# A change to a kernel

A Trainium2 kernel in Tile for eight cores. Each change is traced through the code before it is run; then its result is given, and at the end why.

## The inputs

From the reference program:

~~~python
D_MODEL = 1024
BATCH = 1
SEQ = 2048
DEPTH = 1
N_MIXERS = 4
EPS = 1e-6
Q_BLOCK = 128
CHUNK = 64
ML_HEADS = 8
ML_DV = D_MODEL // ML_HEADS
ML_DQK = D_MODEL // (2 * ML_HEADS)
SB_HEADS = 16
SB_DH = D_MODEL // SB_HEADS
FX_HEADS = 16
FX_DH = D_MODEL // FX_HEADS
GLA_HEADS = 4
GLA_DK = D_MODEL // (2 * GLA_HEADS)
GLA_DV = D_MODEL // GLA_HEADS
GLA_RANK = 16
GLA_TAU = 16.0
D_FF = ((8 * D_MODEL + 3 * 256 - 1) // (3 * 256)) * 256
ML_IN = 2 * ML_HEADS * ML_DQK + 2 * ML_HEADS * ML_DV + 2 * ML_HEADS
SB_IN = 3 * SB_HEADS * SB_DH
FX_IN = 4 * FX_HEADS * FX_DH + FX_HEADS
GLA_IN = 2 * GLA_HEADS * GLA_DK + 2 * GLA_HEADS * GLA_DV + GLA_RANK
kernel_name = 'hybrid_mlstm_stickbreak_fox_gla_trunk'
_drawn_inputs = setup_float32
def setup_float32(seed: int = 0) -> dict:
    key = jax.random.key(0)
    keys = jax.random.split(key, 26)
    f32 = jnp.float32
    def nrm(i, shape, scale):
        return jax.random.normal(keys[i], shape, f32) * scale
    n_ml = len(range(0, DEPTH, N_MIXERS))
    n_sb = len(range(1, DEPTH, N_MIXERS))
    n_fx = len(range(2, DEPTH, N_MIXERS))
    n_gla = len(range(3, DEPTH, N_MIXERS))
    d = D_MODEL
    ml_b_if = jnp.concatenate([
        jnp.broadcast_to(nrm(10, (n_ml, ML_HEADS), 0.1), (n_ml, ML_HEADS)),
        jnp.linspace(3.0, 6.0, ML_HEADS, dtype=f32)[None, :] + nrm(11, (n_ml, ML_HEADS), 0.1)], axis=-1)
    return {
        'x': nrm(0, (BATCH, SEQ, d), 1.0),
        'mix_norm_g': 1.0 + nrm(1, (DEPTH, d), 0.05),
        'ffn_norm_g': 1.0 + nrm(2, (DEPTH, d), 0.05),
        'ffn_w_gate': nrm(3, (DEPTH, d, D_FF), d ** -0.5),
        'ffn_w_up': nrm(4, (DEPTH, d, D_FF), d ** -0.5),
        'ffn_w_down': nrm(5, (DEPTH, D_FF, d), D_FF ** -0.5),
        'ml_w_in': nrm(6, (n_ml, d, ML_IN), d ** -0.5),
        'ml_b_if': ml_b_if,
        'ml_norm_g': 1.0 + nrm(7, (n_ml, ML_HEADS * ML_DV), 0.05),
        'ml_w_out': nrm(8, (n_ml, ML_HEADS * ML_DV, d), (ML_HEADS * ML_DV) ** -0.5),
        'sb_w_in': nrm(9, (n_sb, d, SB_IN), d ** -0.5),
        'sb_w_out': nrm(12, (n_sb, SB_HEADS * SB_DH, d), (SB_HEADS * SB_DH) ** -0.5),
        'fx_w_in': nrm(13, (n_fx, d, FX_IN), d ** -0.5),
        'fx_b_f': jnp.linspace(2.0, 5.0, FX_HEADS, dtype=f32)[None, :] + nrm(14, (n_fx, FX_HEADS), 0.1),
        'fx_q_norm_g': 1.0 + nrm(15, (n_fx, FX_DH), 0.05),
        'fx_k_norm_g': 1.0 + nrm(16, (n_fx, FX_DH), 0.05),
        'fx_w_out': nrm(17, (n_fx, FX_HEADS * FX_DH, d), (FX_HEADS * FX_DH) ** -0.5),
        'gla_w_in': nrm(18, (n_gla, d, GLA_IN), d ** -0.5),
        'gla_w_gate_up': nrm(19, (n_gla, GLA_RANK, GLA_HEADS * GLA_DK), GLA_RANK ** -0.5),
        'gla_b_gate': nrm(20, (n_gla, GLA_HEADS * GLA_DK), 0.1),
        'gla_norm_g': 1.0 + nrm(21, (n_gla, GLA_HEADS * GLA_DV), 0.05),
        'gla_w_out': nrm(22, (n_gla, GLA_HEADS * GLA_DV, d), (GLA_HEADS * GLA_DV) ** -0.5),
    }
def setup_float32(seed=0):
    import zlib
    import numpy as np
    out = dict(_drawn_inputs(seed))
    spreads = {}
    factors = {}
    for name, (base, spread) in spreads.items():
        noise = np.random.default_rng([zlib.crc32(name.encode()), seed]).standard_normal(out[name].shape)
        drawn = base * np.exp(spread * noise) if base else spread * noise
        out[name] = jnp.asarray(drawn.astype(out[name].dtype))
    for name, factor in factors.items():
        out[name] = (out[name] * factor).astype(out[name].dtype)
    return out
def setup_inputs():
    return {k: jnp.asarray(v).astype(jnp.bfloat16) for k, v in setup_float32(0).items()}
~~~

## The kernel

This version passes the check below.

~~~python
from contextlib import ExitStack
from itertools import islice
import numpy as np
import ml_dtypes
import concourse.bass as bass
from concourse import mybir
from concourse.libnrt import (
    PhysicalAddress,
    get_dma_mask_from_physical,
    logical_to_physical_core_id,
)
F32 = mybir.dt.float32
BF16 = mybir.dt.bfloat16
I32 = mybir.dt.int32
ACT = mybir.ActivationFunctionType
ALU = mybir.AluOpType
AX = mybir.AxisListType
ET = mybir.EngineType
N_CORES = 8
P = 128
D = 1024
KT = D // P
T = 256
NT = T // P
H = 8
DK = 64
DV = 128
FF = 2816
NF = FF // P
EPS = 1e-6
NEG = -1.0e30
VS = 130
LW = T + N_CORES + 1
HS = 4 * 3.2**2 / DV
NFIRST = 6
def input_shard_spec():
    return {"x": (None, ("core_a", "core_b", "hbm"), None)}
def _consts():
    c = np.zeros((72, H * 128 + 4 * 128), np.float32)
    for part in range(3):
        for h in range(H):
            row = 32 * part + h
            c[row, h * 128 : (h + 1) * 128] = 1.0
            base = H * 128 + (h // 2) * 128 + (h % 2) * 64
            c[row, base : base + 64] = 1.0
    return c.astype(ml_dtypes.bfloat16)
def _rank_masks():
    m = np.zeros((N_CORES, H, 2 * N_CORES), np.float32)
    for r in range(N_CORES):
        m[r, :, :N_CORES] = np.where(np.arange(N_CORES) < r, 0.0, NEG)
        m[r, :, N_CORES:] = np.where(np.arange(N_CORES) < r, 1.0, 0.0)
    return m
def kernel(tc, ins, outs):
    with tc.manual_schedule(engines={ET.PE, ET.Activation, ET.DVE, ET.Pool, ET.SP}):
        _body(tc, ins, outs)
def _body(tc, ins, outs):
    nc = tc.nc
    out = outs[0]
    groups = [list(range(N_CORES))]
    const_d = nc.inline_tensor(_consts(), name="const_tab")
    mask_d = nc.inline_tensor(_rank_masks(), name="rank_tab")
    x_v = ins["x"][0].rearrange("(t p) d -> p t d", p=P)
    w_in = ins["ml_w_in"][0].rearrange("(k p) n -> p k n", p=P)
    w_out = ins["ml_w_out"][0].rearrange("(k p) n -> p k n", p=P)
    w_g = ins["ffn_w_gate"][0].rearrange("(k p) n -> p k n", p=P)
    w_u = ins["ffn_w_up"][0].rearrange("(k p) n -> p k n", p=P)
    w_d = ins["ffn_w_down"][0].rearrange("(k p) n -> p k n", p=P)
    out_v = out[0].rearrange("(r t p) d -> p r t d", p=P, t=NT)
    with (
        tc.tile_pool(name="wts", bufs=12) as wp,
        tc.tile_pool(name="sb", bufs=1) as sb,
        tc.tile_pool(name="sm", bufs=2) as sm,
        tc.tile_pool(name="ps", bufs=1, space=bass.MemoryType.PSUM) as psum,
    ):
        V, S, G_, PE = nc.vector, nc.scalar, nc.gpsimd, nc.tensor
        mm = PE.matmul
        class Ring:
            count = 0
            def __init__(self, banks):
                self.banks, self.i = banks, 0
            def tile(self, shape, dtype, name, tag=None, at=None):
                if at is None:
                    at = self.banks[self.i % len(self.banks)]
                    self.i += 1
                Ring.count += 1
                return psum.tile(shape, dtype, name=name, tag="p%d" % Ring.count, offset=2048 * at)
        ps, pt = Ring(range(6)), Ring((6, 7))
        gn = sb.tile([KT, 2, P], BF16, name="gn")
        G_.dma_start(out=gn[:, 0, :], in_=ins["mix_norm_g"][0].rearrange("(k p) -> k p", p=P))
        idt = sb.tile([P, 128], BF16, name="idt")
        ident = idt[:]
        G_.memset(ident, 1.0)
        G_.affine_select(
            out=ident, in_=ident, pattern=[[1, 128]], compare_op=ALU.is_equal, fill=0.0, base=0, channel_multiplier=-1
        )
        bif = sb.tile([40, 1], BF16, name="bif")
        bsrc = ins["ml_b_if"][0].rearrange("(g h o) -> g h o", g=2, o=1)
        G_.dma_start(out=bif[0:H, :], in_=bsrc[0])
        G_.dma_start(out=bif[32:40, :], in_=bsrc[1])
        gath = sb.tile([H, N_CORES, 2], F32, name="gath")
        recv2 = sb.tile([P, 2, N_CORES, 2, DV + 1], BF16, name="recv2", tag="rh")
        recv = [recv2[:, i] for i in range(2)]
        exch = ExitStack()
        cc = exch.enter_context(
            tc.collective(replica_groups=groups, shared_outs=[gath[:], recv2[:]], sems=3, stream="g")
        )
        S.preload_act_table_set("natural_log_exp_and_others")
        x_sb = sb.tile([P, NT, D], BF16, name="x_sb")
        for c in range(2):
            nc.sync.dma_start(out=x_sb[:, 0, c * 512 : (c + 1) * 512], in_=x_v[:, 0, c * 512 : (c + 1) * 512])
        nc.sync.dma_start(out=x_sb[:, 1, :], in_=x_v[:, 1, :])
        cst = sb.tile([72, H * 128 + 4 * 128], BF16, name="cst")
        wif = sb.tile([P, KT, 16], BF16, name="wif")
        warm = sb.tile([P, 128], BF16, name="warm", tag="PT")
        V.memset(warm[:], 0.5)
        epsc = sb.tile([P, 1], F32, name="epsc")
        V.memset(epsc[:], EPS)
        def walloc(kn, cn):
            return wp.tile([P, kn, cn], BF16, name="w", tag="w")
        def wfill(w, src, k0, c0, parts=1, part=None):
            kn, cn = w.shape[1], w.shape[2]
            step = kn // parts
            for i in range(parts) if part is None else [part]:
                nc.sync.dma_start(
                    out=w[:, i * step : (i + 1) * step, :],
                    in_=src[:, k0 + i * step : k0 + (i + 1) * step, c0 : c0 + cn],
                )
            return w
        wk = wfill(walloc(8, 512), w_in, 0, 512, parts=4, part=0)
        wfill(wk, w_in, 0, 512, parts=4, part=1)
        nc.sync.dma_start(out=wif[:], in_=w_in[:, :, 3072:3088])
        wfill(wk, w_in, 0, 512, parts=4, part=2)
        wfill(wk, w_in, 0, 512, parts=4, part=3)
        nc.sync.dma_start(out=gn[:, 1, :], in_=ins["ffn_norm_g"][0].rearrange("(k p) -> k p", p=P))
        wv = [walloc(8, 512), walloc(8, 512)]
        for part in range(2):
            wfill(wv[0], w_in, 0, 1024, parts=4, part=part)
        wfill(wv[0], w_in, 0, 1024, parts=2, part=1)
        wfill(wv[1], w_in, 0, 1536)
        pid = nc.sync.partition_id()
        rmask = sb.tile([H, 2 * N_CORES], F32, name="rmask")
        nc.sync.dma_start(out=rmask[:], in_=mask_d[bass.ds(pid, 1), :, :].rearrange("a h c -> (a h) c"))
        sel = lambda h: cst[0:72, h * 128 : (h + 1) * 128]
        selp = lambda p: cst[0:72, (H + p) * 128 : (H + p + 1) * 128]
        glT = sb.tile([P, 2, NT, 96], BF16, name="glT")
        G_.memset(glT[:], 0.0)
        rows = sb.tile([64, T], F32, name="rows")
        G_.memset(rows[:], 0.0)
        zer8 = sb.tile([H, N_CORES], F32, name="zer8")
        G_.memset(zer8[:], 0.0)
        id32 = sb.tile([P, 128], F32, name="id32")
        G_.tensor_copy(id32[:], ident)
        bif32 = sb.tile([40, 1], F32, name="bif32")
        G_.tensor_copy(bif32[0:H, :], bif[0:H, :])
        G_.tensor_copy(bif32[32:40, :], bif[32:40, :])
        R3 = sb.tile([96, LW], BF16, name="R3")
        G_.memset(R3[:], 0.0)
        kz = sb.tile([P, H, T], BF16, name="kz", tag="kz")
        G_.memset(kz[:], 0.0)
        vaug = sb.tile([P, NT, H, VS], BF16, name="vaug", tag="vaug")
        G_.memset(vaug[:, :, :, DV : DV + 1], 1.0)
        Cb = sb.tile([P, 4, 2, DV + 1], BF16, name="Cb")
        G_.memset(Cb[:], 0.0)
        gT32 = sb.tile([P, 2 * KT], F32, name="gT32")
        gmix32 = gT32[:, 0:KT]
        gffn32 = gT32[:, KT : 2 * KT]
        pw = ps.tile([P, 128], F32, name="pw", at=6)
        def spin(n):
            for _ in range(n):
                mm(pw[:], warm[:, 0:128], warm[:], start=True, stop=True)
        spin(18)
        MAGIC = float(0x5F3759DF)
        def rsqrt16(dst, src):
            y = sm.tile([P, 1], F32, name="y", tag="n1y")
            a = sm.tile([P, 1], F32, name="a", tag="n1a")
            V.tensor_scalar(y[:].bitcast(I32), src.bitcast(I32), -0.5, MAGIC, ALU.mult, ALU.add)
            for sub, d in ((3.0, y[:]), (12.0, dst)):
                V.scalar_tensor_tensor(a[:], y[:], src, y[:], ALU.mult, ALU.mult)
                V.scalar_tensor_tensor(d, a[:], sub, y[:], ALU.subtract, ALU.mult)
        def rsqrt_cols(dst, src, n):
            y = sm.tile([P, n], F32, name="y", tag="n8y")
            a = sm.tile([P, n], F32, name="a", tag="n8a")
            b = sm.tile([P, n], F32, name="b", tag="n8b")
            V.tensor_scalar(y[:].bitcast(I32), src.bitcast(I32), -0.5, MAGIC - 2.0**31, ALU.mult, ALU.add)
            V.tensor_tensor(a[:], y[:], src, ALU.mult)
            V.tensor_tensor(a[:], a[:], y[:], ALU.mult)
            V.scalar_tensor_tensor(b[:], a[:], 4.2, a[:], ALU.subtract, ALU.mult)
            V.scalar_tensor_tensor(b[:], b[:], 7.0, a[:], ALU.add, ALU.mult)
            V.scalar_tensor_tensor(dst, b[:], 7.0, y[:], ALU.subtract, ALU.mult)
        uT = sb.tile([P, KT, T], BF16, name="uT", tag="uT")
        sq = sm.tile([P, D], BF16, name="sq", tag="sq", bufs=1)
        ss = sm.tile([P, 2], F32, name="ss")
        ssv = sm.tile([P, 2], F32, name="ssv")
        def sq_act(t):
            S.activation(sq[:, 512:], x_sb[:, t, 512:], ACT.Square, accum_out=ss[:, t : t + 1])
        def sq_first(t, eng):
            x, o, acc = x_sb[:, t, 0:512], sq[:, 0:512], ssv[:, t : t + 1]
            if eng is V:
                V.scalar_tensor_tensor(o, x, 1.0 / D, x, ALU.mult, ALU.mult, accum_out=acc)
            else:
                S.activation(o, x, ACT.Square, scale=D**-0.5, accum_out=acc)
        def g_transpose(i, at):
            tg = ps.tile([P, KT], BF16, name="tg", at=at)
            PE.transpose(tg[:], gn[:, i, :], ident[0:KT, 0:KT])
            return tg
        sq_first(0, V)
        sq_act(0)
        for t in range(NT):
            for half in range(2):
                tp = ps.tile([P, 4, P], BF16, name="tp1", tag="mm")
                for j in range(4):
                    k = half * 4 + j
                    PE.transpose(tp[:, j, :], x_sb[:, t, k * P : (k + 1) * P], ident)
                if (t, half) == (0, 0):
                    tg = g_transpose(0, 7)
                    V.tensor_copy(gmix32, tg[:])
                if (t, half) == (1, 1):
                    spin(2)
                nv = 0 if (t, half) == (0, 1) else 4
                step = 2 if (t, half) == (1, 0) else 4
                for j in range(0, nv, step):
                    k0 = half * 4 + j
                    V.tensor_tensor(
                        uT[:, k0 : k0 + step, t * P : (t + 1) * P], tp[:, j : j + step, :],
                        gmix32[:, k0 : k0 + step].unsqueeze(2).broadcast_to([P, step, P]), ALU.mult,
                    )
                for j in range(nv, 4):
                    k = half * 4 + j
                    S.activation(
                        uT[:, k, t * P : (t + 1) * P], tp[:, j, :], ACT.Copy, scale=gmix32[:, k : k + 1]
                    )
        sq_first(1, S)
        sq_act(1)
        ms2 = sm.tile([P, 2], F32, name="ms2")
        V.scalar_tensor_tensor(ms2[:], ss[:], 1.0 / D, ssv[:], ALU.mult, ALU.add)
        lnm = sm.tile([P, 2], F32, name="lnm")
        S.activation(lnm[:], ms2[:], ACT.Ln, bias=epsc[:])
        rs = sb.tile([P, 2], F32, name="rs")
        S.activation(rs[:], lnm[:], ACT.Exp, scale=-0.5)
        rsh = sb.tile([P, 2], F32, name="rsh")
        pre = ps.tile([P, NT, 2, H], F32, name="pre", tag="mm")
        kT = sb.tile([P, 4, T], BF16, name="kT")
        pks = [ps.tile([P, T], F32, name="pk", tag="mm") for p in range(4)]
        gl = ps.tile([72, T], F32, name="gl", tag="mm")
        for t in range(NT):
            for p in range(4):
                for k in range(2):
                    mm(
                        pks[p][:, t * P : (t + 1) * P], wk[:, k, p * P : (p + 1) * P], uT[:, k, t * P : (t + 1) * P],
                        start=(t == 0 and k == 0), stop=False, skip_group_check=True,
                    )
        for kq in range(1, 4):
            for p in range(4):
                if (kq, p) == (1, 1):
                    for t in range(NT):
                        for k in range(KT):
                            mm(
                                pre[:, t].rearrange("p g h -> p (g h)"), uT[:, k, t * P : (t + 1) * P], wif[:, k, :],
                                start=(k == 0), stop=(k == KT - 1),
                            )
                    gl32 = sm.tile([P, NT, 2, H], F32, name="gl32", bufs=1)
                    V.tensor_tensor(
                        gl32[:].rearrange("p t g h -> p t (g h)"), pre[:].rearrange("p t g h -> p t (g h)"),
                        rs[:].unsqueeze(2).broadcast_to([P, NT, 2 * H]), ALU.mult,
                    )
                    lnx = lnm[:].unsqueeze(2).broadcast_to([P, NT, H])
                    V.tensor_copy(glT[:, 0, :, 64:72], lnx)
                    parts = [glT[:, i, :, 0:64].rearrange("p t (g c) -> p t g c", g=2)[:, :, :, 0:H] for i in range(2)]
                    V.tensor_copy(parts[0], gl32[:])
                    V.tensor_tensor(glT[:, 1, :, 64:72], lnx, glT[:, 0, :, 64:72], ALU.subtract)
                    V.tensor_tensor(parts[1], gl32[:], parts[0], ALU.subtract)
                    V.tensor_scalar(rsh[:], rs[:], 0.5, None, ALU.mult)
                if (kq, p) == (2, 2):
                    for t in range(NT):
                        for part in range(2):
                            mm(
                                gl[:, t * P : (t + 1) * P], glT[:, part, t, 0:72], ident,
                                start=(part == 0), stop=(part == 1),
                            )
                for k in (2 * kq, 2 * kq + 1):
                    mm(
                        pks[p][:], wk[:, k, p * P : (p + 1) * P], uT[:, k, :], start=False, stop=(k == KT - 1),
                        skip_group_check=True,
                    )
        abn = sm.tile([40, 2, T], F32, name="abn", bufs=1)
        ab, mn = abn[32:40, 0, :], abn[32:40, 1, :]
        S.activation(ab, gl[32:40, :], ACT.Abs, bias=bif32[32:40, :])
        S.activation(ab, ab, ACT.Exp, scale=-1.0)
        S.activation(ab, ab, ACT.Ln, bias=1.0)
        for p in range(4):
            S.activation(kT[:, p, :], pks[p][:], ACT.Copy, scale=DK**-0.5)
        S.preload_act_table_set("exp_and_others")
        V.tensor_scalar(mn, gl[32:40, :], bif32[32:40, :], 0.0, ALU.add, ALU.min)
        lnr = sb.tile([H, T], F32, name="lnr")
        V.tensor_scalar(lnr[:], gl[64:72, :], -0.5, None, ALU.mult)
        Fc = sb.tile([H, T], F32, name="Fc")
        V.tensor_tensor_scan(Fc[:], mn, ab, 0.0, ALU.add, ALU.subtract)
        a_r = abn[0:H, 0, :]
        V.scalar_tensor_tensor(a_r, gl[0:H, :], bif32[0:H, :], Fc[:], ALU.add, ALU.subtract)
        Ml = sb.tile([H, T], F32, name="Ml")
        V.tensor_tensor_scan(Ml[:], a_r, a_r, NEG, ALU.max, ALU.max)
        gsend = sb.tile([H, 2], F32, name="gsend")
        V.tensor_copy(gsend[:, 0:1], Fc[:, T - 1 : T])
        V.tensor_copy(gsend[:, 1:2], Ml[:, T - 1 : T])
        V.tensor_tensor(rows[0:H, :], a_r, lnr[:], ALU.add)
        nA = sm.tile([H, 1], F32, name="nA")
        V.tensor_scalar(nA[:], Ml[:, T - 1 : T], -1.0, None, ALU.mult)
        inc = cc.remote_dma_broadcast_einops(gath[:], gsend[:], remote_sem=cc.sems[0], repeat="R p f -> S p R f")
        cc.wait_inc(cc.sems[0], inc, acquire=[gath[:]])
        wq = walloc(8, 512)
        wo = [walloc(8, 512), walloc(8, 512)]
        G_.memset(cst[:, 0:1], 0.0)
        nc.sync.dma_start(out=cst[:], in_=const_d[:])
        wfill(wq, w_in, 0, 0)
        wfill(wo[0], w_in, 0, 2048)
        for p in range(4):
            G_.tensor_copy(kz[0:64, 2 * p, :], kT[0:64, p, :])
            G_.tensor_copy(kz[64:128, 2 * p + 1, :], kT[64:128, p, :])
        S.activation(rows[32 : 32 + H, :], rows[0:H, :], ACT.Exp, bias=nA[:])
        aw = sb.tile([P, NT, 64], F32, name="aw")
        kw = sb.tile([P, NT, H, DK], BF16, name="kw")
        class VProj:
            def __init__(self, i, t, at=None):
                self.i, self.t, self.pv = i, t, ps.tile([P, 512], F32, name="pv", at=at)
            def mul(self, ks=range(KT), mid=None, when=4):
                for k in ks:
                    if k == when and mid:
                        mid()
                    mm(
                        self.pv[:], uT[:, k, self.t * P : (self.t + 1) * P], wv[self.i][:, k, :],
                        start=(k == 0), stop=(k == KT - 1),
                    )
            def copy(self, eng=S):
                dst = vaug[:, self.t, 4 * self.i : 4 * self.i + 4, 0:DV]
                src = self.pv[:].rearrange("p (h e) -> p h e", h=4)
                if eng is S:
                    S.activation(dst, src, ACT.Copy, scale=rs[:, self.t : self.t + 1])
                else:
                    V.tensor_scalar(dst, src, rs[:, self.t : self.t + 1], None, ALU.mult)
        def vproj(i, t, at):
            v = VProj(i, t, at)
            v.mul()
            v.copy()
        csend = [sb.tile([P, 2, DV + 1], BF16, name="csend%d" % i) for i in range(2)]
        def states(i):
            for pp in range(2):
                p = 2 * i + pp
                pc = ps.tile([P, 2, DV + 1], F32, name="pc", tag="mm")
                for t in range(NT):
                    mm(
                        pc[:], kw[:, t, 2 * p : 2 * p + 2, :], vaug[:, t, 2 * p : 2 * p + 2, 0 : DV + 1],
                        start=(t == 0), stop=(t == NT - 1),
                    )
                V.tensor_copy(csend[i][0:64, pp, :], pc[0:64, 0, :])
                S.copy(csend[i][64:128, pp, :], pc[64:128, 1, :])
            inc = cc.remote_dma_broadcast_einops(
                recv[i].rearrange("p r a f -> p r (a f)"), csend[i][:].rearrange("p a f -> p (a f)"),
                remote_sem=cc.sems[1 + i], repeat="R p f -> S p R f",
            )
            cc.wait_inc(cc.sems[1 + i], inc, acquire=[recv[i]])
        def aw_cols():
            tpf = ps.tile([P, NT, 64], F32, name="tpf", at=3)
            for t in range(NT):
                PE.transpose(tpf[:, t, :], rows[:, t * P : (t + 1) * P], id32[0:64, 0:64])
            S.copy(aw[:], tpf[:])
        def kw_mid():
            aw_cols()
            for t in range(NT):
                tk = pt.tile([P, 4, P], BF16, name="tk", tag="tp")
                for p in range(4):
                    PE.transpose(tk[:, p, :], kT[:, p, t * P : (t + 1) * P], ident)
                if t == 0:
                    V.tensor_tensor(
                        kw[:, t, :, :],
                        tk[:].rearrange("p a (b d) -> p (a b) d", b=2),
                        aw[:, t, 32 : 32 + H].unsqueeze(2).broadcast_to([P, H, DK]),
                        ALU.mult,
                    )
                    vp0[0].copy()
                for h in range(H if t else 0):
                    S.activation(
                        kw[:, t, h, :], tk[:, h // 2, (h % 2) * DK : (h % 2 + 1) * DK], ACT.Copy,
                        scale=aw[:, t, 32 + h : 33 + h],
                    )
        vp0 = [VProj(0, t) for t in range(NT)]
        for ks in (range(4), range(4, KT)):
            for t in range(NT):
                vp0[t].mul(ks, mid=kw_mid if t else None, when=5)
        vp0[1].copy()
        tg1 = g_transpose(1, 4)
        inclF = sm.tile([H, N_CORES], F32, name="inclF")
        V.tensor_tensor_scan(inclF[:], gath[:, :, 0], zer8[:], 0.0, ALU.add, ALU.add)
        bj = sm.tile([H, N_CORES], F32, name="bj")
        V.tensor_tensor(bj[:], gath[:, :, 1], inclF[:], ALU.subtract)
        prv = sm.tile([H, N_CORES], F32, name="prv")
        pr = sm.tile([H, 1], F32, name="pr")
        V.scalar_tensor_tensor(
            prv[:], gath[:, :, 0], 1.0, rmask[:, N_CORES:], ALU.mult, ALU.mult, accum_out=pr[:]
        )
        V.tensor_tensor(bj[:], bj[:], gath[:, :, 0], ALU.add)
        V.tensor_tensor(bj[:], bj[:], rmask[:, 0:N_CORES], ALU.add)
        mx = sm.tile([H, 1], F32, name="mx")
        V.reduce_max(mx[:], bj[:], AX.X)
        V.tensor_scalar(mx[:], mx[:], 0.0, None, ALU.max)
        X = sb.tile([H, LW], F32, name="X")
        m_in = X[:, T + N_CORES : LW]
        V.tensor_tensor(m_in, pr[:], mx[:], ALU.add)
        V.tensor_scalar(X[:, T : T + N_CORES], bj[:], mx[:], None, ALU.subtract)
        nM = sb.tile([H, T], F32, name="nM")
        V.tensor_scalar(nM[:], Ml[:], m_in, -1.0, ALU.max, ALU.mult)
        V.tensor_tensor(X[:, 0:T], nM[:], lnr[:], ALU.add)
        vproj(1, 0, 2)
        ps.i = 0
        nmx = sb.tile([H, T], F32, name="nmx")
        r1 = sb.tile([H, LW], F32, name="r1")
        V.tensor_copy(R3[0:H, :], X[:])
        V.tensor_tensor(r1[:], X[:], R3[0:H, :], ALU.subtract)
        V.tensor_copy(R3[32 : 32 + H, :], r1[:])
        V.tensor_tensor(r1[:], r1[:], R3[32 : 32 + H, :], ALU.subtract)
        V.tensor_copy(R3[64 : 64 + H, :], r1[:])
        V.tensor_scalar(gffn32, tg1[:], 1.0 / 16.0, None, ALU.mult)
        states(0)
        V.tensor_tensor(nmx[:], nM[:], Fc[:], ALU.subtract)
        V.tensor_scalar(nmx[:], nmx[:], 40.0, 0.5 * float(np.log(HS)), ALU.min, ALU.add)
        ngb = sb.tile([P, D], BF16, name="ngb")
        def wo1_half(i):
            k = slice(4 * i, 4 * i + 4)
            G_.memset(wo[1][:, 4 * i, 0:1], 0.0)
            nc.sync.dma_start(out=wo[1][:, k, :], in_=w_in[:, k, 2560:3072])
        wo1_half(0)
        PT = sb.tile([P, H, T + P], BF16, name="PT", tag="PT")
        wi = sb.tile([P, 4, T], BF16, name="wi", tag="u")
        mcol = sm.tile([P, 4], F32, name="mcol")
        def decay(p, at=None):
            pd = ps.tile([P, 2, T], F32, name="pd", at=at)
            for hh in range(2):
                h = 2 * p + hh
                mm(pd[:, hh, :], sel(h), R3[0:72, 0:T], start=(hh == 0), stop=(hh == 1))
            def exps():
                for hh in range(2):
                    h = 2 * p + hh
                    S.activation(PT[:, h, 0:T], pd[:, hh, :], ACT.Exp, bias=aw[:, 0, h : h + 1])
                    S.activation(PT[:, h, T:], pd[:, hh, P:T], ACT.Exp, bias=aw[:, 1, h : h + 1])
            def wis():
                for hh in range(2):
                    r = slice(64 * hh, 64 * hh + 64)
                    S.activation(wi[r, p, :], pd[r, hh, :], ACT.Exp, bias=mcol[r, p : p + 1])
            return exps, wis
        v11 = VProj(1, 1, 3)
        v11.mul(range(6))
        exps0, wis0 = decay(0, 2)
        exps0()
        v11.mul(range(6, KT))
        v11.copy(V)
        pbg = ps.tile([P, 4, N_CORES + 1], F32, name="pbg", at=7)
        for p in range(4):
            mm(pbg[:, p, :], selp(p), R3[0:72, T:LW], start=True, stop=True)
        V.tensor_copy(mcol[:], pbg[:, :, N_CORES])
        G = sb.tile([P, 4, N_CORES], F32, name="G")
        S.activation(G[:], pbg[:, :, 0:N_CORES], ACT.Exp)
        wis0()
        J = N_CORES - 1
        acc = sb.tile([P, 4, DV + 1], F32, name="acc")
        terms = sb.tile([P, J, DV + 1], F32, name="terms")
        def term(dst, p, j):
            S.activation(dst, recv[p // 2][:, j, p % 2, :], ACT.Copy, scale=G[:, p, j : j + 1])
        def combine(pairs):
            for j in range(1, J - 1):
                for p in pairs:
                    yield lambda p=p, j=j: V.scalar_tensor_tensor(
                        acc[:, p, :], recv[p // 2][:, j, p % 2, :], G[:, p, j : j + 1], acc[:, p, :],
                        ALU.mult, ALU.add,
                    )
            for p in pairs:
                for hh in range(2):
                    r = slice(64 * hh, 64 * hh + 64)
                    yield lambda p=p, hh=hh, r=r: V.scalar_tensor_tensor(
                        Cb[r, p, hh, :], recv[p // 2][r, J - 1, p % 2, :], G[r, p, J - 1 : J], acc[r, p, :],
                        ALU.mult, ALU.add,
                    )
        def combine_pool(p):
            for j in range(1, J - 1):
                yield lambda j=j: G_.tensor_tensor(
                    acc[:, p, :], terms[:, 0, :] if j == 1 else acc[:, p, :], terms[:, j, :], ALU.add
                )
            for hh in range(2):
                r = slice(64 * hh, 64 * hh + 64)
                yield lambda hh=hh, r=r: G_.tensor_tensor(Cb[r, p, hh, :], acc[r, p, :], terms[r, J - 1, :], ALU.add)
        def run(it, n=None):
            for op in it if n is None else islice(it, n):
                op()
        og = sb.tile([P, NT, D], BF16, name="og")
        def oproj(t, i, at=None, mids={}):
            po = ps.tile([P, 512], F32, name="po", at=at)
            for k in range(KT):
                if k in mids:
                    mids[k]()
                mm(po[:], uT[:, k, t * P : (t + 1) * P], wo[i][:, k, :], start=(k == 0), stop=(k == KT - 1))
            return po
        def gate_tanh(t, po):
            th = sm.tile([P, 512], F32, name="th", tag="no", bufs=2)
            S.activation(th[:], po[:], ACT.Tanh, scale=rsh[:, t : t + 1])
            return th
        def gate_mul(t, i, th):
            c = slice(i * 512, (i + 1) * 512)
            V.scalar_tensor_tensor(og[:, t, c], th[:], 1.0, ngb[:, c], ALU.add, ALU.mult)
        def gate_pool(t, i, th):
            c = slice(i * 512, (i + 1) * 512)
            G_.tensor_scalar(th[:], th[:], 1.0, None, ALU.add)
            G_.tensor_tensor(og[:, t, c], th[:], ngb[:, c], ALU.mult)
        def causal(p):
            blk = PT[:, 2 * p : 2 * p + 2, :].rearrange("p h (b c) -> p h b c", c=P)[:, :, 0:3:2, :]
            G_.affine_select(
                out=blk, in_=blk, pattern=[[0, 2], [0, 2], [1, P]], compare_op=ALU.is_ge, fill=0.0, base=0,
                channel_multiplier=-1,
            )
        def scores(p):
            ops = []
            for h in (2 * p, 2 * p + 1):
                psx = px.tile([P, T + P], F32, name="psx")
                mm(psx[:, 0:T], kz[:, h, 0:P], qT[:, p, :], start=True, stop=False)
                mm(psx[:, T:], kz[:, h, P:T], qT[:, p, P:T], start=False, stop=True)
                ops.append(lambda h=h, psx=psx: V.tensor_tensor(PT[:, h, :], psx[:], PT[:, h, :], ALU.mult))
            ops.append(lambda: G_.tensor_tensor(qw[:, p, :], qT[:, p, :], wi[:, p, :], ALU.mult))
            return ops
        qT = sb.tile([P, 4, T], BF16, name="qT")
        qw = sb.tile([P, 4, T], BF16, name="qw")
        def qproj(p, at=None):
            pq = ps.tile([P, T], F32, name="pq", at=at)
            for k in range(KT):
                mm(pq[:], wq[:, k, p * P : (p + 1) * P], uT[:, k, :], start=(k == 0), stop=(k == KT - 1))
            S.copy(qT[:, p, :], pq[:])
        ps.banks, px, ps.i = (2, 0, 1, 3), Ring((4, 5, 6, 7)), 0
        exps1, wis1 = decay(1, 4)
        ps.i = 1
        states(1)
        exch.close()
        wo1_half(1)
        nc.sync.dma_start(out=ngb[:], in_=ins["ml_norm_g"][0:1, :].broadcast_to([P, D]))
        wout = [walloc(8, 512), walloc(8, 512)]
        for i in range(2):
            wfill(wout[i], w_out, 0, 512 * i)
        ff = []
        for f in range(0, 4, 4):
            ff.append((wfill(walloc(8, 4 * P), w_g, 0, f * P), wfill(walloc(8, 4 * P), w_u, 0, f * P)))
        cpool, cdve1, cdve23 = combine_pool(0), combine([1]), combine([2, 3])
        term(acc[:, 1, :], 1, 0)
        for j in range(3):
            term(terms[:, j, :], 0, j)
        run(cdve1)
        exps1()
        wis1()
        for j in range(3, J):
            term(terms[:, j, :], 0, j)
        ps.banks, ps.i = (0, 1, 2, 3), 4
        causal(0)
        run(cpool, 2)
        causal(1)
        run(cpool)
        qproj(0, 3)
        ps.i += 1
        qproj(1)
        enr = sb.tile([H, T], F32, name="enr")
        S.activation(enr[:], nmx[:], ACT.Exp, scale=2.0)
        term(acc[:, 2, :], 2, 0)
        term(acc[:, 3, :], 3, 0)
        run(cdve23)
        po = oproj(0, 0)
        s0 = scores(0)
        th00 = gate_tanh(0, po)
        for f in decay(2):
            f()
        causal(2)
        qproj(2)
        run(s0)
        run(scores(1))
        for f in decay(3):
            f()
        enm = sb.tile([P, NT, H], F32, name="enm")
        tpf = ps.tile([P, NT, H], F32, name="tpf")
        for t in range(NT):
            PE.transpose(tpf[:, t, :], enr[:, t * P : (t + 1) * P], id32[0:H, 0:H])
        S.copy(enm[:], tpf[:])
        causal(3)
        qproj(3)
        S.activation(th00[:], th00[:], ACT.Copy, bias=1.0)
        G_.tensor_tensor(og[:, 0, 0:512], th00[:], ngb[:, 0:512], ALU.mult)
        po = oproj(0, 1, mids={3: lambda: run(scores(2)), 7: lambda: run(scores(3))})
        th01 = gate_tanh(0, po)
        gate_pool(0, 1, th01)
        phs = {}
        sqs = {}
        mss = {}
        for t in range(NT):
            sqs[t] = sm.tile([P, H, DV + 1], F32, name="sqh", tag="sqh", bufs=2)
            mss[t] = sm.tile([P, H], F32, name="ms", tag="ms")
        def pv(t, p, at):
            ph = ps.tile([P, 2, DV + 1], F32, name="ph", at=at)
            phs[t, p] = ph
            for hh in range(2):
                h = 2 * p + hh
                blocks = [(0, 0)] if t == 0 else [(0, P), (1, T)]
                for bi, (s, c) in enumerate(blocks):
                    mm(
                        ph[:, hh, :], PT[:, h, c : c + P], vaug[:, s, h, 0 : DV + 1],
                        start=(hh == 0 and bi == 0), stop=False, skip_group_check=True,
                    )
            mm(
                ph[:], qw[:, p, t * P : (t + 1) * P], Cb[:, p, :, :], start=False, stop=True,
                skip_group_check=True,
            )
            if (t, p) == (1, 3):
                for hh in range(2):
                    S.activation(
                        sqs[t][:, 6 + hh, 0:DV], ph[:, hh, 0:DV], ACT.Square, scale=HS**0.5,
                        accum_out=mss[t][:, 6 + hh : 7 + hh],
                    )
                S.activation(sqs[t][:, 6:8, DV], ph[:, :, DV], ACT.Square, scale=HS**0.5)
            else:
                S.activation(sqs[t][:, 2 * p : 2 * p + 2, :], ph[:], ACT.Square, scale=HS**0.5)
        hgs = {t: sm.tile([P, D], BF16, name="hg", tag="hg", bufs=2) for t in range(NT)}
        scs = {}
        def reduces(t, pairs):
            for p in pairs:
                V.reduce_sum(mss[t][:, 2 * p : 2 * p + 2], sqs[t][:, 2 * p : 2 * p + 2, 0:DV], AX.X)
        def head_scale(t):
            dd = sm.tile([P, H], F32, name="dd")
            V.tensor_tensor(dd[:], sqs[t][:, :, DV], enm[:, t, :], ALU.max)
            V.scalar_tensor_tensor(dd[:], dd[:], EPS * DV, mss[t][:], ALU.mult, ALU.add)
            scs[t] = sm.tile([P, H], F32, name="sc")
            rsqrt_cols(scs[t][:], dd[:], H)
        def applies(t, heads):
            for h in heads:
                V.scalar_tensor_tensor(
                    hgs[t][:, h * DV : (h + 1) * DV], phs[t, h // 2][:, h % 2, 0:DV], scs[t][:, h : h + 1],
                    og[:, t, h * DV : (h + 1) * DV], ALU.mult, ALU.mult,
                )
        def applies_act(t, heads):
            c = slice(heads[0] * DV, (heads[-1] + 1) * DV)
            for h in heads:
                S.activation(
                    hgs[t][:, h * DV : (h + 1) * DV], phs[t, h // 2][:, h % 2, 0:DV], ACT.Copy,
                    scale=scs[t][:, h : h + 1],
                )
            V.tensor_tensor(hgs[t][:, c], hgs[t][:, c], og[:, t, c], ALU.mult)
        h_sb = sb.tile([P, NT, D], F32, name="h_sb")
        u2 = sb.tile([P, NT, D], BF16, name="u2", tag="u")
        u2T = sb.tile([P, KT, T], BF16, name="u2T", tag="uT")
        ss2s = {}
        def hg_transpose(t, banks):
            hgT = sm.tile([P, KT, P], BF16, name="hgT", bufs=2)
            def step(half, copy=V.tensor_copy):
                tp = ps.tile([P, 4, P], BF16, name="tp", at=banks[half])
                for j in range(4):
                    k = half * 4 + j
                    PE.transpose(tp[:, j, :], hgs[t][:, k * P : (k + 1) * P], ident)
                copy(hgT[:, 4 * half : 4 * half + 4, :], tp[:])
            return hgT, step
        def w_out_half(t, hgT, i, at, mid=None, when=4):
            if i == 0:
                ss2s[t] = sm.tile([P, 2], F32, name="ss2")
            py = ps.tile([P, 512], F32, name="py", at=at)
            for k in range(KT):
                if k == when and mid:
                    mid()
                mm(py[:], hgT[:, k, :], wout[i][:, k, :], start=(k == 0), stop=(k == KT - 1))
            return py
        def residual(t, i, py):
            hs = h_sb[:, t, i * 512 : (i + 1) * 512]
            V.tensor_tensor(hs, py[:], x_sb[:, t, i * 512 : (i + 1) * 512], ALU.add)
        def residual_sq(t, i):
            hs = h_sb[:, t, i * 512 : (i + 1) * 512]
            sq2 = sm.tile([P, 512], BF16, name="sq2", tag="sq", bufs=1)
            S.activation(sq2[:], hs, ACT.Square, accum_out=ss2s[t][:, i : i + 1])
        def rms2(t):
            ss2 = ss2s[t]
            sst = sm.tile([P, 2], F32, name="sst")
            V.tensor_scalar(sst[:, 0:1], ss2[:, 0:1], 1.0 / D, EPS, ALU.mult, ALU.add)
            V.scalar_tensor_tensor(sst[:, 1:2], ss2[:, 1:2], 1.0 / D, sst[:, 0:1], ALU.mult, ALU.add)
            rs2 = sm.tile([P, 1], F32, name="rs2")
            rsqrt16(rs2[:], sst[:, 1:2])
            return rs2
        def rms2_apply(t, rs2):
            V.tensor_scalar(u2[:, t, 0:512], h_sb[:, t, 0:512], rs2[:], None, ALU.mult)
            S.activation(u2[:, t, 512:], h_sb[:, t, 512:], ACT.Copy, scale=rs2[:])
        def u2_transpose(t):
            for half in range(2):
                tp = pt.tile([P, 4, P], BF16, name="tp", tag="tp")
                for j in range(4):
                    k = half * 4 + j
                    PE.transpose(tp[:, j, :], u2[:, t, k * P : (k + 1) * P], ident)
                k0 = half * 4
                nv = 4 if half == 0 else 0
                if nv:
                    V.tensor_tensor(
                        u2T[:, k0 : k0 + nv, t * P : (t + 1) * P], tp[:, 0:nv, :],
                        gffn32[:, k0 : k0 + nv].unsqueeze(2).broadcast_to([P, nv, P]), ALU.mult,
                    )
                for j in range(nv, 4):
                    k = half * 4 + j
                    S.activation(
                        u2T[:, k, t * P : (t + 1) * P], tp[:, j, :], ACT.Copy, scale=gffn32[:, k : k + 1]
                    )
        def pv0_late():
            pv(0, 2, 3)
            pv(0, 3, 0)
        pv(0, 1, 2)
        pv(0, 0, 1)
        reduces(0, (1, 0))
        po10 = oproj(1, 0, at=4, mids={4: pv0_late})
        gate_pool(1, 0, gate_tanh(1, po10))
        pv(1, 0, 6)
        pv(1, 1, 7)
        reduces(0, (2, 3))
        head_scale(0)
        applies(0, range(4))
        applies_act(0, range(4, 8))
        reduces(1, (0,))
        po11 = oproj(1, 1, at=5)
        hgT0, tr0 = hg_transpose(0, (1, 3))
        hgT1, tr1 = hg_transpose(1, (1, 3))
        pv(1, 2, 4)
        tr0(0)
        reduces(1, (1,))
        gate_pool(1, 1, gate_tanh(1, po11))
        pv(1, 3, 2)
        tr0(1)
        reduces(1, (2,))
        S.preload_act_table_set("silu_and_others")
        head_scale(1)
        py0 = w_out_half(0, hgT0, 0, 0)
        applies(1, range(4))
        applies_act(1, range(4, 8))
        residual(0, 0, py0)
        py1 = w_out_half(0, hgT0, 1, 5, mid=lambda: tr1(0, S.copy), when=6)
        residual_sq(0, 0)
        residual(0, 1, py1)
        tr1(1)
        residual_sq(0, 1)
        rms2_apply(0, rms2(0))
        pt.banks = (1, 3)
        ps.banks = (0, 2, 4, 5, 6, 7)
        residual(1, 0, w_out_half(1, hgT1, 0, 6))
        py11 = w_out_half(1, hgT1, 1, 7, mid=lambda: u2_transpose(0), when=5)
        residual_sq(1, 0)
        residual(1, 1, py11)
        residual_sq(1, 1)
        hidT = sb.tile([P, NF, T], BF16, name="hidT", tag="rh")
        def ffn(f, c0, cn):
            wg, wu = ff[f // 4]
            j = f % 4
            pg = ps.tile([P, cn], F32, name="pg")
            pu = ps.tile([P, cn], F32, name="pu")
            ks = [range(KT)] if f else [range(4), range(4, KT)]
            for kr in ks:
                for pp, w in ((pg, wg), (pu, wu)):
                    for k in kr:
                        mm(
                            pp[:], w[:, k, j * P : (j + 1) * P], u2T[:, k, c0 : c0 + cn],
                            start=(k == 0), stop=(k == KT - 1),
                        )
            sg = sm.tile([P, T], BF16, name="sg")
            S.activation(sg[:, 0:cn], pg[:], ACT.Silu)
            V.tensor_tensor(hidT[:, f, c0 : c0 + cn], pu[:], sg[:, 0:cn], ALU.mult)
        for f in range(4, NF, 4):
            n = min(4, NF - f)
            ff.append((wfill(walloc(8, n * P), w_g, 0, f * P), wfill(walloc(8, n * P), w_u, 0, f * P)))
        for f in range(NFIRST):
            if f == 1:
                r1s = rms2(1)
            if f == 2:
                rms2_apply(1, r1s)
            if f == NFIRST - 1:
                u2_transpose(1)
            ffn(f, 0, P)
        for f in range(NFIRST):
            ffn(f, P, P)
        for f in range(NFIRST, NF):
            ffn(f, 0, T)
        wd = []
        for f in range(0, NF, 4):
            n = min(4, NF - f)
            wd.append(wfill(walloc(n, D), w_d, f, 0))
        pieces = [
            (0, 0, [512]), (0, 512, [512]), (1, 0, [256]), (1, 256, [256]), (1, 512, [256]), (1, 768, [128, 64, 64]),
        ]
        obs, sends = [], []
        for i, (t, p0, cns) in enumerate(pieces):
            ob = sb.tile([P, sum(cns)], BF16, name="ob%d" % i, tag=("kz", "vaug", "PT", "ob3", "ob4", "ob5")[i])
            obs.append(ob)
            c = 0
            for cn in cns:
                py = ps.tile([P, cn], F32, name="py2", tag="mm")
                c0 = p0 + c
                for f in range(NF):
                    mm(
                        py[:], hidT[:, f, t * P : (t + 1) * P], wd[f // 4][:, f % 4, c0 : c0 + cn],
                        start=(f == 0), stop=(f == NF - 1),
                    )
                V.tensor_tensor(ob[:, c : c + cn], py[:], h_sb[:, t, c0 : c0 + cn], ALU.add)
                sends.append((i, slice(c, c + cn)))
                c += cn
        bufs = [wp.tile([P, N_CORES, sum(p[2])], BF16, name="og_all", tag="w") for p in pieces]
        with tc.collective(
            replica_groups=groups, shared_outs=[b[:] for b in bufs], sems=len(pieces) + 1, stream="o"
        ) as cc:
            for arm in tc.SwitchCoreId([ET.Pool, ET.SP], n=256):
                rank = arm.logical % N_CORES
                base = arm.logical - rank
                phys = [
                    logical_to_physical_core_id(base + r, arm.node_id_4, trn_type="TRN2") for r in range(N_CORES)
                ]
                masks = [get_dma_mask_from_physical(phys[r], phys[0]) for r in range(N_CORES)]
                far = [int(masks[r].bit_count() < 16) for r in range(N_CORES)]
                end = len(pieces) - 1
                sem = lambda i, g: cc.sems[i + g if i == end else i]
                if rank:
                    pa = PhysicalAddress.from_phys(phys[0], node_id=arm.node_id_4)
                    for i, c in sends:
                        cc.remote_dma(
                            bufs[i][:, rank, c], obs[i][:, c], remote_sem=sem(i, far[rank]),
                            pid=pa.pnc, routing_id=pa.rid, dma_engine_mask=masks[rank],
                        )
                else:
                    cc.wait_entry_barrier(synchronizes=[b[:] for b in bufs])
                    for i, (t, c0, cns) in enumerate(pieces):
                        cn = sum(cns)
                        nc.sync.dma_start(out=out_v[:, 0, t, c0 : c0 + cn], in_=obs[i][:])
                        for g in range(2 if i == end else 1):
                            members = [r for r in range(1, N_CORES) if i < end or far[r] == g]
                            runs = []
                            for r in members:
                                if runs and runs[-1][1] == r:
                                    runs[-1][1] = r + 1
                                else:
                                    runs.append([r, r + 1])
                            if not runs:
                                continue
                            cc.wait_inc(
                                sem(i, g), sum(masks[r].bit_count() for r in members) * len(cns),
                                acquire=[bufs[i][:, a:b, :] for a, b in runs],
                            )
                            for a, b in runs:
                                nc.sync.dma_start(out=out_v[:, a:b, t, c0 : c0 + cn], in_=bufs[i][:, a:b, :])
~~~

## The check

Each version is built for the chip and then run in the instruction-level simulator with its race detector on. The run must end, and the outputs must be finite and agree with the reference within bounds. A version can fail by a data race, a semaphore race, a deadlock, NaN or inf, wrong values, a read of memory that it has not written, or a refusal by the build. The simulator fills memory that was never written with NaN and refuses most reads of bytes that still belong to an earlier tile. Tile gives a tile its slot at its first write; tiles of one tag take their slots in the order in which the code first writes them, while other ready work may be reordered; a deadlock over slots is found when the kernel is built. The race detector takes semaphore waits and drains, with what follows from them, as order. Queue order serves between TensorE's matmuls and transposes, except in the row-tile case below; on another engine it does not order a compute instruction's write after an earlier compute instruction's read, whatever the distance. It also counts as data races, when nothing orders them, two engines on one PSUM bank and 32-partition quadrant, reads included; two matmuls from different row tiles of one tiling mode into one bank and quadrant; and two Pool instructions in which different Q7 cores both read or both write the same 16 partitions, the cores being counted from each operand's start partition. A wait on an engine's compute instruction covers its earlier compute instructions. Most reads of SBUF or PSUM bytes last written under another tensor's name are refused, padding included.

## Change 1, to the kernel above

~~~diff
--- before.py
+++ after.py
@@ -330,9 +330,9 @@
                         self.pv[:], uT[:, k, self.t * P : (self.t + 1) * P], wv[self.i][:, k, :],
                         start=(k == 0), stop=(k == KT - 1),
                     )
-            def copy(self, eng=S):
-                dst = vaug[:, self.t, 4 * self.i : 4 * self.i + 4, 0:DV]
-                src = self.pv[:].rearrange("p (h e) -> p h e", h=4)
+            def copy(self, eng=S, heads=range(4)):
+                dst = vaug[:, self.t, 4 * self.i : 4 * self.i + 4, 0:DV][:, heads[0] : heads[-1] + 1]
+                src = self.pv[:].rearrange("p (h e) -> p h e", h=4)[:, heads[0] : heads[-1] + 1]
                 if eng is S:
                     S.activation(dst, src, ACT.Copy, scale=rs[:, self.t : self.t + 1])
                 else:
@@ -447,24 +447,25 @@
                     S.activation(wi[r, p, :], pd[r, hh, :], ACT.Exp, bias=mcol[r, p : p + 1])
             return exps, wis
         v11 = VProj(1, 1, 3)
-        v11.mul(range(6))
+        v11.mul()
+        v11.copy(S, range(2))
+        v11.copy(V, range(2, 4))
         exps0, wis0 = decay(0, 2)
-        exps0()
-        v11.mul(range(6, KT))
-        v11.copy(V)
         pbg = ps.tile([P, 4, N_CORES + 1], F32, name="pbg", at=7)
         for p in range(4):
             mm(pbg[:, p, :], selp(p), R3[0:72, T:LW], start=True, stop=True)
         V.tensor_copy(mcol[:], pbg[:, :, N_CORES])
         G = sb.tile([P, 4, N_CORES], F32, name="G")
         S.activation(G[:], pbg[:, :, 0:N_CORES], ACT.Exp)
-        wis0()
+        exps0()
         J = N_CORES - 1
         acc = sb.tile([P, 4, DV + 1], F32, name="acc")
         terms = sb.tile([P, J, DV + 1], F32, name="terms")
-        def term(dst, p, j):
-            S.activation(dst, recv[p // 2][:, j, p % 2, :], ACT.Copy, scale=G[:, p, j : j + 1])
+        def term(j):
+            S.activation(terms[:, j, :], recv[0][:, j, 0, :], ACT.Copy, scale=G[:, 0, j : j + 1])
         def combine(pairs):
+            for p in pairs:
+                yield lambda p=p: V.tensor_scalar(acc[:, p, :], recv[p // 2][:, 0, p % 2, :], G[:, p, 0:1], None, ALU.mult)
             for j in range(1, J - 1):
                 for p in pairs:
                     yield lambda p=p, j=j: V.scalar_tensor_tensor(
@@ -478,14 +479,19 @@
                         Cb[r, p, hh, :], recv[p // 2][r, J - 1, p % 2, :], G[r, p, J - 1 : J], acc[r, p, :],
                         ALU.mult, ALU.add,
                     )
-        def combine_pool(p):
-            for j in range(1, J - 1):
-                yield lambda j=j: G_.tensor_tensor(
-                    acc[:, p, :], terms[:, 0, :] if j == 1 else acc[:, p, :], terms[:, j, :], ALU.add
-                )
+        def combine_pool(nact):
+            for j in range(1, J):
+                if nact <= j + 1 < J:
+                    yield lambda j=j + 1: G_.tensor_scalar(
+                        terms[:, j, :], recv[0][:, j, 0, :], G[:, 0, j : j + 1], None, ALU.mult
+                    )
+                if j < J - 1:
+                    yield lambda j=j: G_.tensor_tensor(
+                        acc[:, 0, :], terms[:, 0, :] if j == 1 else acc[:, 0, :], terms[:, j, :], ALU.add
+                    )
             for hh in range(2):
                 r = slice(64 * hh, 64 * hh + 64)
-                yield lambda hh=hh, r=r: G_.tensor_tensor(Cb[r, p, hh, :], acc[r, p, :], terms[r, J - 1, :], ALU.add)
+                yield lambda hh=hh, r=r: G_.tensor_tensor(Cb[r, 0, hh, :], acc[r, 0, :], terms[r, J - 1, :], ALU.add)
         def run(it, n=None):
             for op in it if n is None else islice(it, n):
                 op()
@@ -521,7 +527,7 @@
                 mm(psx[:, 0:T], kz[:, h, 0:P], qT[:, p, :], start=True, stop=False)
                 mm(psx[:, T:], kz[:, h, P:T], qT[:, p, P:T], start=False, stop=True)
                 ops.append(lambda h=h, psx=psx: V.tensor_tensor(PT[:, h, :], psx[:], PT[:, h, :], ALU.mult))
-            ops.append(lambda: G_.tensor_tensor(qw[:, p, :], qT[:, p, :], wi[:, p, :], ALU.mult))
+            ops.append(lambda: (G_ if p < 2 else V).tensor_tensor(qw[:, p, :], qT[:, p, :], wi[:, p, :], ALU.mult))
             return ops
         qT = sb.tile([P, 4, T], BF16, name="qT")
         qw = sb.tile([P, 4, T], BF16, name="qw")
@@ -543,15 +549,12 @@
         ff = []
         for f in range(0, 4, 4):
             ff.append((wfill(walloc(8, 4 * P), w_g, 0, f * P), wfill(walloc(8, 4 * P), w_u, 0, f * P)))
-        cpool, cdve1, cdve23 = combine_pool(0), combine([1]), combine([2, 3])
-        term(acc[:, 1, :], 1, 0)
-        for j in range(3):
-            term(terms[:, j, :], 0, j)
+        cpool, cdve1, cdve23 = combine_pool(3), combine([1]), combine([2, 3])
         run(cdve1)
+        term(0)
+        term(1)
+        term(2)
         exps1()
-        wis1()
-        for j in range(3, J):
-            term(terms[:, j, :], 0, j)
         ps.banks, ps.i = (0, 1, 2, 3), 4
         causal(0)
         run(cpool, 2)
@@ -560,29 +563,31 @@
         qproj(0, 3)
         ps.i += 1
         qproj(1)
+        wis0()
+        wis1()
         enr = sb.tile([H, T], F32, name="enr")
         S.activation(enr[:], nmx[:], ACT.Exp, scale=2.0)
-        term(acc[:, 2, :], 2, 0)
-        term(acc[:, 3, :], 3, 0)
         run(cdve23)
         po = oproj(0, 0)
         s0 = scores(0)
         th00 = gate_tanh(0, po)
-        for f in decay(2):
-            f()
+        exps2, wis2 = decay(2)
+        exps2()
         causal(2)
         qproj(2)
+        wis2()
         run(s0)
         run(scores(1))
-        for f in decay(3):
-            f()
+        exps3, wis3 = decay(3)
+        exps3()
         enm = sb.tile([P, NT, H], F32, name="enm")
-        tpf = ps.tile([P, NT, H], F32, name="tpf")
+        tpf = ps.tile([P, NT, H], F32, name="tpf", at=0)
         for t in range(NT):
             PE.transpose(tpf[:, t, :], enr[:, t * P : (t + 1) * P], id32[0:H, 0:H])
         S.copy(enm[:], tpf[:])
         causal(3)
         qproj(3)
+        wis3()
         S.activation(th00[:], th00[:], ACT.Copy, bias=1.0)
         G_.tensor_tensor(og[:, 0, 0:512], th00[:], ngb[:, 0:512], ALU.mult)
         po = oproj(0, 1, mids={3: lambda: run(scores(2)), 7: lambda: run(scores(3))})
~~~

### Trace

1. Hunks in order.
- `VProj.copy` gains `heads`; it narrows `dst` in `vaug` and `src` in `pv`.
- `v11` (bank 3) runs all eight k at once and is copied half by S, half by V; `exps0` moves after the write of `G`, and `wis0` leaves this place.
- `term(j)` covers only pair 0; `combine` opens with a V `tensor_scalar` into `acc[:, p, :]`.
- `combine_pool(nact)` adds Pool `tensor_scalar` products into `terms`.
- `qw` for p of 2 and 3 moves to V.
- The S terms shrink to 0, 1, 2; `wis0`, `wis1` follow `qproj(1)`.
- `wis2`, `wis3` move after `qproj(2)`, `qproj(3)`; `tpf` goes to `at=0`, so `ps.i` is one lower from there on.

2. `copy` shapes. `vaug[:, t, 4:8, 0:DV]` is [128, 4, 128]. With `range(2)` the slice is 0:2, with `range(2, 4)` it is 2:4, and `src` is cut alike. Together the two copies cover heads 4 to 7 of t = 1. The default `range(4)` gives 0:4, which is the old range, so the other callers keep their meaning. Every byte of the old copy still has a writer.

3. Do S and V meet on bank 3 in the two halves of `v11.copy`? Both read all four quadrants of one bank, and a pair of reads there counts as a race when unordered. The two reads are of one tile, `self.pv`, and no manual semaphore is written here; Tile derives its dependencies per bank and serialises two engines on the same bank of one tensor. The kernel has the same shape in `V.tensor_copy(mcol[:], pbg[:, :, N_CORES])` beside `S.activation(G[:], pbg[:, :, 0:N_CORES], ACT.Exp)`. The halves run one after the other; the Trainium skill's PSUM page makes that order necessary, and the bank tracking supplies it.

4. Does `pd` of `decay(0, 2)` survive in bank 2 until the late `wis0`? Tiles between the two calls:
- `v11` is already copied out; `pbg` takes bank 7; `decay(1, 4)` takes bank 4.
- `ps.banks` is (2, 0, 1, 3) with `ps.i = 1`, so `states(1)` takes banks 0 and 1.
- Banks become (0, 1, 2, 3) with `ps.i = 4`. `qproj(0, 3)` takes bank 3, `ps.i` becomes 5, and `qproj(1)` takes bank 1.

Nothing takes bank 2. The next taker is `oproj(0, 0)` with i = 6, bank 2, traced after `wis0()`. Its wait for the old tile points backwards, so no slot cycle arises.

5. `pd` of `decay(1, 4)` sits in bank 4 until `wis1`. The `px` ring first hands out bank 4 in `s0 = scores(0)`, which is traced after `wis1()`. That closes bank 4.

6. The rest of the ring, by hand.
- i = 7: `decay(2)` bank 3, after `pq` of `qproj(0, 3)` was read by `S.copy`.
- i = 8: `qproj(2)` bank 0. `wis2` reads bank 3 after it.
- i = 9: `decay(3)` bank 1, whose `pq` of `qproj(1)` was copied.
- `tpf` at 0: `pq` of `qproj(2)` was copied by S before.
- i = 10: `qproj(3)` bank 2, whose `po` was read by `gate_tanh(0, po)`.
- `wis3` reads bank 1, not yet retaken.
- i = 11: `oproj(0, 1)` bank 3, after `wis2`.

Then `pv(0, 1, 2)` follows the copy of `qproj(3)`, `pv(0, 0, 1)` follows `wis3`, `pv(0, 2, 3)` follows `th01`, and `pv(0, 3, 0)` follows `S.copy(enm[:], tpf[:])`. No tile is retaken ahead of its last traced reader.

7. `ps.i` is now 12 instead of 13 at the FFN. With banks (0, 2, 4, 5, 6, 7), f = 0 takes 0 and 2, f = 1 takes 4 and 5, f = 2 takes 6 and 7. Bank 7 held `py11`, read by `residual(1, 1, py11)`; bank 6 was read by `residual(1, 0, ...)`; bank 5 held `py1`; bank 2 held `ph` of (1, 3), read in `applies_act(1, ...)`. All those reads are traced earlier. `u2_transpose` keeps banks 1 and 3 through `pt`.

8. `combine_pool(3)` with J = 7.
- j = 1: 3 <= 2 is false; acc = terms0 + terms1.
- j = 2: writes terms3, then adds terms2.
- j = 3, 4, 5: writes terms4, 5, 6 and adds terms3, 4, 5.
- j = 6: 7 < 7 is false and 6 < 6 is false, so nothing.
- The two halves write `Cb` from acc plus terms6.

S writes terms 0, 1, 2. Each of the seven is written once before its read, and the sum matches the old one. The default `j=j + 1` is bound when the lambda is made, so the index does not drift. `run(cpool, 2)` takes the first add and the product for terms3; the rest follows.

9. Pool hazards. The products and adds cover 128 partitions from start 0, so core k keeps its own 16. Only the half at 64:128 shifts cores: it reads `acc` and `terms[:, 6]`, last written by full-width Pool instructions. The Trainium skill's GPSIMD page says consecutive Pool instructions are no barrier between cores; the read after write on `acc` gets a wait, which covers the earlier product as well. The following Pool instruction is `causal(2)`, the same neighbour as before. Operands are SBUF: bf16 `recv[0]`, fp32 pointer scalar `G[:, 0, j : j + 1]`, fp32 output; nothing touches PSUM.

10. Does Pool read `recv[0]` before it lands? `cc.wait_inc(cc.sems[1 + i], inc, acquire=[recv[i]])` in `states(0)` and `states(1)` stands before these reads and names the tile, so Tile has a producer for every reader. The internals of the acquire are not printed. The later `hidT` shares tag `rh` and waits for all accessors of `recv2`, the new Pool reads included.

11. `combine` now begins with acc = recv0 · G0 on V, then j = 1 to 5, then j = 6 into `Cb`. This is the value S formed before. `acc[:, p]` is written before the first `scalar_tensor_tensor`, and `tensor_scalar(..., None, ALU.mult)` has the form used for `rsh`. Pair 0 belongs to Pool, 1 to 3 to V, on separate columns.

12. `qw` on V for p = 2, 3: `qT` and `wi` are bf16 in SBUF, both from partition 0, so the different-quadrant hang does not apply. `wis2` and `wis3` are traced before `scores(2)` and `scores(3)` run inside `oproj(0, 1)`. `wis0`, `wis1` precede `run(s0)` and `run(scores(1))`. `mcol` is written before any of them. `wi` still precedes `u2` on tag `u`, and `PT` is first written by `exps0`, after the last use of `warm`.

13. Weighing. No fault was found in banks, values, names or order. The riskiest new accesses are the late `wis0` read of bank 2, closed by `po = oproj(0, 0)` standing after it, and the shared read of bank 3, closed by Tile's bank tracking within one tile. A residual doubt is the Pool `tensor_scalar` with a pointer scalar. The forecast is that the version will pass.

Verdict before the run: it passes the check (chance of passing: 88 in 100).

### Result

The version passed the check.

## Why change 1 passed

A near version read memory that it had not written, or went out of bounds:

~~~text
concourse.bass_interp.WorkerFailure: Worker process crashed during simulation: 1 (exit code 1), 2 (exit code 1), 3 (exit code 1), 4 (exit code 1), 5 (exit code 1), 6 (exit code 1), 7 (exit code 1), 8 (exit code 1)
Worker 1 raised RuntimeError: Attempt to read data for sbuf tensor terms_484 (id: 68) accessed memory that's uninitialized
(The other workers' errors are in this exception's `raised`, and on stderr.)
~~~

From that version to this one (the hunks that bear on the fault; 5 others are left out):

~~~diff
--- before.py
+++ after.py
@@ -555,8 +554,9 @@
         term(0)
         term(1)
+        term(2)
         exps1()
         ps.banks, ps.i = (0, 1, 2, 3), 4
         causal(0)
-        run(cpool, 1)
+        run(cpool, 2)
         causal(1)
         run(cpool)
@@ -564,6 +564,6 @@
         ps.i += 1
         qproj(1)
+        wis0()
         wis1()
-        term(2)
         enr = sb.tile([H, T], F32, name="enr")
         S.activation(enr[:], nmx[:], ACT.Exp, scale=2.0)
~~~

The weakest place is the order of writes and reads of `terms`. Pool's sum consumes all seven entries, and the work of filling them is split between S and Pool. The rule comes from the check: for most reads, bytes must be written, in the order the code gives, before the read.

Here S writes entries 0, 1 and 2 with `term(0)`, `term(1)`, `term(2)`, all before `run(cpool, 2)`. `combine_pool(3)` writes entry 3 at j = 2 and entries 4, 5, 6 at j = 3, 4, 5, each before the add that reads it. Entry 6 is read last, by the two `Cb` halves.

The near version had `term(2)` after `wis1()`. There `run(cpool, 1)` and `run(cpool)` together issued the whole Pool sum, the add of `terms[:, 2, :]` included, ahead of `term(2)`. The message names `terms_484` as uninitialized but gives no index. Entry 2 is the only one whose S writer the printed hunks move. Moving `term(2)` ahead of `run(cpool, 2)` removes that. In this version `combine_pool(3)` writes none of entries 0 to 2, so `term(2)` is the only writer of entry 2.

The delayed `wis0` also holds: after `decay(0, 2)`, no tile takes bank 2 before `po = oproj(0, 0)`.

On a chip. No chip run of this version is shown, and a pass in the simulator leaves that open.

The trace in hindsight. Step 8 decided it: "S writes terms 0, 1, 2. Each of the seven is written once before its read". A recount agrees: Pool writes 3 to 6, and the adds read 0 to 5 before the `Cb` halves read 6. Step 13 ranks bank 2 and bank 3 as riskiest, while the near run broke on `terms`.

Step 11 is loose: `tensor_scalar` "has the form used for `rsh`", but `rsh` takes the immediate 0.5. The pointer form on V stands in `VProj.copy`, with `rs[:, self.t : self.t + 1]`.

Step 10 leaves the acquire's internals open; later reads of the acquired buffers wait for the count, which closes it. The pass settles, for the build and simulator, step 13's doubt about Pool `tensor_scalar` with a pointer scalar.

To carry over. When products that feed a running sum are split between two engines, list for each entry the line that writes it and check that the write is traced before the instruction that reads it.
